# A change to a kernel

A Trainium2 kernel in raw Bass. Each change is traced through the code before it is run; then its result is given, and at the end why.

## The inputs

From the reference program:

~~~python
D_MODEL = 1024
BATCH = 1
SEQ = 512
DEPTH = 1
DEC_BATCH = 8
DEC_SEQ = 1
PAST_LEN = 4096
PAGE_SIZE = 128
MIX_WIDTH = D_MODEL
POOL_WIDTH = MIX_WIDTH // 2
POOL_WINDOWS = (2, 4, 8, 16)
POOL_GROUPS = len(POOL_WINDOWS)
POOL_GROUP_DIM = POOL_WIDTH // POOL_GROUPS
POOL_BUF = max(POOL_WINDOWS) - 1
SSD_WIDTH = MIX_WIDTH - POOL_WIDTH
SSD_HEAD_DIM = 64
SSD_HEADS = SSD_WIDTH // SSD_HEAD_DIM
SSD_GROUPS = 2
SSD_STATE = 64
SSD_CONV = 4
SSD_CHUNK = 128
SSD_BC = SSD_GROUPS * SSD_STATE
CONV_DIM = SSD_WIDTH + 2 * SSD_BC
IN_DIM = POOL_WIDTH + SSD_WIDTH + CONV_DIM + SSD_HEADS
N_EXPERT_GROUPS = 4
EXPERTS_PER_GROUP = 8
EXPERT_TOP_K = 2
EXPERT_FF = 256
PLE_DIM = 256
EPS = 1e-6
kernel_name = 'hybrid_pool_ssd_hmoe_step'
~~~

The reference program's inputs, by name, type and shape:

~~~text
x_prompt: float32 [1, 512, 1024]
x_sample: float32 [8, 1, 1024]
p_prompt: float32 [1, 1, 512, 256]
p_sample: float32 [1, 8, 1, 256]
state_pool: float32 [1, 8, 15, 512]
state_conv: float32 [1, 8, 3, 768]
state_ssm: float32 [1, 8, 8, 64, 64]
norm_mix: float32 [1, 1024]
w_in: float32 [1, 1024, 1800]
pool_lin_w: float32 [1, 4, 128, 128]
pool_lin_b: float32 [1, 4, 128]
pool_scale: float32 [1, 512]
conv_w: float32 [1, 4, 768]
conv_b: float32 [1, 768]
dt_bias: float32 [1, 8]
a_log: float32 [1, 8]
d_skip: float32 [1, 8]
ssd_norm: float32 [1, 512]
w_out: float32 [1, 1024, 1024]
norm_ffn: float32 [1, 1024]
router_grp_w: float32 [1, 1024, 4]
router_grp_b: float32 [1, 4]
router_exp_w: float32 [1, 1024, 32]
router_exp_b: float32 [1, 32]
exp_w_gate: float32 [1, 4, 8, 1024, 256]
exp_w_up: float32 [1, 4, 8, 1024, 256]
exp_w_down: float32 [1, 4, 8, 256, 1024]
norm_ple: float32 [1, 1024]
ple_gate_w: float32 [1, 1024, 1024]
ple_gate_b: float32 [1, 1024]
ple_proj_w: float32 [1, 256, 1024]
norm_final: float32 [1024]
~~~

## The kernel

This version passes the check below. Parts that the changes do not touch are left out, as marked.

~~~python
import concourse.bass as bass
from concourse import mybir
from contextlib import ExitStack
F32 = mybir.dt.float32
BF16 = mybir.dt.bfloat16
I32 = mybir.dt.int32
U32 = mybir.dt.uint32
ALU = mybir.AluOpType
ACT = mybir.ActivationFunctionType
AX = mybir.AxisListType
P = 128
D = 1024
KT = D // P
SEQ, NS = 512, 8
TOK = SEQ + NS
HALF = TOK // 2
NT = 5
ROWS = [128, 128, 128, 128, NS]
TAIL = [4, 0, 1, 2, 3]
ORDER = [0, 1, 4, 2, 3]
# ... lines 21 to 24 left out
PW, NG, WINS, BUF = 512, 4, (2, 4, 8, 16), 15
# ... lines 26 to 32 left out
S = 64
EXTRA = 2 * TOK // S
NB = NE + EXTRA
U = 4
NBT = NB + 2 * U
NP_ = NBT // 2
MAIN = NE // 2
NBX = NBT - NE
HEAD = 24
HP = HEAD // 2
NGU, NDN = 7, 5
EPS = 1e-6
def gu_slot(b):
    return (b + 4) % NGU if b < HEAD else (b - HEAD) % U
def dn_slot(b):
    return b % NDN if b < HEAD else (b - HEAD) % U
LOOP_GU = [sum(gu_slot(b) == s for b in range(HEAD)) for s in range(U)]
LOOP_DN = [sum(dn_slot(b) == s for b in range(HEAD)) for s in range(U)]
GU = KT * 2 * FF
DN = 2 * D
# ... lines 53 to 58 stand in the diff
    c = np.zeros((P, NCONST), np.float32)
    i = np.arange(P)
    c[:, C_ID:C_ID + P] = np.eye(P)
    c[:, C_CAUSAL:C_CAUSAL + P] = i[None, :] >= i[:, None]
    c[:, C_BEFORE:C_BEFORE + P] = i[:, None] < i[None, :]
    c[:, C_ONES:C_ONES + P] = 1
    c[:, C_I2:C_I2 + 64] = (i[:, None] % 64) == np.arange(64)[None, :]
    for g, w in enumerate(WINS):
        c[:, C_INV + 16 * g:C_INV + 16 * g + 16] = 1.0 / np.minimum(np.arange(16) + 1, w)
        for b in range(NS):
            for tau in range(BUF):
                c[b * BUF + tau, C_POOLSEL + 8 * g + b] = tau >= BUF + 1 - w
    c[:, C_IOTA:C_IOTA + S] = np.arange(S)
    for t in range(NT):
# ... lines 73 to 78 stand in the diff
            h[2 * t + p // 64, H_EXP + t * P + p] = 1
    for k in range(NH):
        h[k, H_ROW + k * P:H_ROW + (k + 1) * P] = 1
    return c, h
def build(nc, a, o):
    ctx = ExitStack()
    with ctx:
        def sem(name):
            return ctx.enter_context(nc.semaphore(name))
        class Steps:
            def __init__(self, eng, own):
                self.eng, self.own, self.n = eng, own, 0
            def __call__(self, ins):
                self.n += 1
                ins.then_inc(self.own, 1)
                self.eng.wait_ge(self.own, self.n)
        top = [0]
        def region(n):
# ... lines 97 to 118 left out
        mem = ctx.enter_context(nc.sbuf_tensor("mem", [P, top[0]], F32))
# ... lines 120 to 129 left out
        const = at(R_const, NCONST)
        ident = const[:, C_ID:C_ID + P]
        ones = const[:, C_ONES:C_ONES + P]
        eps = const[:, C_EPS:C_EPS + 1]
        h1 = at(R_x, NT, D)
# ... lines 135 to 152 left out
        junk = at(R_g, D)
# ... lines 154 to 184 left out
        uT = at(R_tb, 2, KT * P)
        posh = at(R_pos, 2 * NT, S)
        blkx = at(R_pos + 2 * NT * S, 2 * NT, NBX)
        G = at(R_g, 2, D)
        sg = mem[S:2 * S, R_act:R_act + 2 * FF].rearrange("p (a b) -> p a b", b=FF)
        act_tok = mem[S:2 * S, R_dt:R_dt + 2 * FF].rearrange("p (a b) -> p a b", b=FF)
        actT = at(R_actT, 2, 2 * S)
        ysb = at(R_row, 2, D)
        Yg = at(R_gu, 2 * NT, D)
        yout = at(R_gu + 2 * NT * D, NT, D)
        sm = [R_small]
        def small(*shape, rows=P):
            r = at(sm[0], *shape, rows=rows)
            n = 1
            for s in shape:
                n *= s
            sm[0] += n
            assert sm[0] <= R_small + 1184
# ... lines 203 to 209 stand in the diff
        te = small(NC_, NH)
        cd = small(NC_, NH)
        xcs = small(XT, NS, TAPS)
        cprod = stmp[:, 0, 0:XT * NS * TAPS].rearrange("p (m b k) -> p m b k", b=NS, k=TAPS)
        vs = v[:, :, BUF + SEQ:BUF + TOK]
        vsum = small(NG, NS)
        cst = small(XT, 11)
        vst = small(NG, 23)
        dx = small(4, NS + 1)
        ys = small(4, NS)
        h9 = small(NS + 1, rows=NH)
        hv = small(4, rows=NH)
        rbias = small(NL)
        w_rt = small(KT, NL)
        idle = small(8)
        g_ffn = vec[:, V_GFN:V_GFN + KT]
        ss0 = small(NT)
        wgt = small(NT, 2)
        t_sq = small(NT, 2)
        t_part = small(NT)
        f_sq = small(NT, 3)
        f_part = small(NT, 2)
# ... lines 232 to 295 left out
        own_act = sem("own_act")
# ... lines 297 to 312 left out
        s_rstd_u = sem("s_rstd_u")
# ... lines 314 to 328 left out
        s_convs_pre = sem("s_convs_pre")
        s_cst_T = sem("s_cst_T")
        s_cst_out = sem("s_cst_out")
        s_cst_ready = sem("s_cst_ready")
        s_diag_ready = sem("s_diag_ready")
        s_dt_exp = sem("s_dt_exp")
        s_dt_ln = sem("s_dt_ln")
        s_dt_neg = sem("s_dt_neg")
        s_dt_ready = sem("s_dt_ready")
        s_dt_u = sem("s_dt_u")
        s_dta_ready = sem("s_dta_ready")
        s_eE_done = sem("s_eE_done")
        s_eE_out = sem("s_eE_out")
        s_exp_a = sem("s_exp_a")
        s_f_T = sem("s_f_T")
        s_f_g = sem("s_f_g")
        s_f_gb = sem("s_f_gb")
        s_f_h2 = sem("s_f_h2")
# ... lines 347 to 355 stand in the diff
        s_gated = sem("s_gated")
        s_gn_done = sem("s_gn_done")
        s_gn_ln = sem("s_gn_ln")
        s_gn_out = sem("s_gn_out")
        s_h9_ready = sem("s_h9_ready")
        s_idle = sem("s_idle")
        s_inproj_done = sem("s_inproj_done")
        s_inproj_out = sem("s_inproj_out")
        s_lg_done = sem("s_lg_done")
        s_lg_out = sem("s_lg_out")
        s_m_ready = sem("s_m_ready")
        s_mixP_ready = sem("s_mixP_ready")
        s_mix_ready = sem("s_mix_ready")
        s_oh_ready = sem("s_oh_ready")
        s_outp_done = sem("s_outp_done")
        s_outp_out = sem("s_outp_out")
        s_pads = sem("s_pads")
# ... lines 373 to 379 stand in the diff
        s_rt_ready = sem("s_rt_ready")
        s_samp_done = sem("s_samp_done")
        s_scan1_done = sem("s_scan1_done")
        s_scan1_out = sem("s_scan1_out")
        s_seg_exp = sem("s_seg_exp")
        s_sg_ready = sem("s_sg_ready")
        s_sq_out = sem("s_sq_out")
        s_states_T = sem("s_states_T")
        s_states_in = sem("s_states_in")
        s_te_in = sem("s_te_in")
        s_te_ready = sem("s_te_ready")
        s_uT_ready = sem("s_uT_ready")
        s_uTr_done = sem("s_uTr_done")
        s_uTr_out = sem("s_uTr_out")
        s_u_ready = sem("s_u_ready")
        s_up_done = sem("s_up_done")
        s_vst_ready = sem("s_vst_ready")
        s_xdtE_ready = sem("s_xdtE_ready")
# ... lines 398 to 417 left out
        def _(sp):
# ... lines 419 to 422 left out
            sp.dma_start(const, a["consts"]).then_inc(ld_const, 16)
            for t in range(NT):
                src = a["x_prompt"][0, t * P:(t + 1) * P, :] if t < 4 else a["x_sample"][:, 0, :]
                sp.dma_start(h1[0:ROWS[t], t, :], src).then_inc(ld_x[t], 16)
# ... lines 427 to 503 left out
            for t in TAIL:
                sp.dma_start(Yg[0:ROWS[t], 2 * t:2 * t + 2, :],
                             y_dram[2 * t * P:2 * (t * P + ROWS[t]), :].rearrange("(p k) n -> p k n", k=2)
                             ).then_inc(yg_full[t], 16)
            for i, t in enumerate(TAIL):
                rows = ROWS[t]
# ... lines 510 to 512 left out
                dst = o["y_p"][0, t * P:(t + 1) * P, :] if t < 4 else o["y_s"][:, 0, :]
                sp.dma_start(dst, yout[0:rows, t, :]).then_inc(st_out, 16)
            t = TAIL[NT - 1]
            for h in (1, 0):
                if h == 0:
                    sp.wait_ge(s_f_ya, 1)
                hh = slice(h * 512, (h + 1) * 512)
                sp.dma_start(o["y_p"][0, t * P:(t + 1) * P, hh], yout[:, t, hh]).then_inc(st_out, 16)
# ... lines 521 to 525 left out
        def _(pe):
            def transpose(dst, src, n):
                return pe.transpose(dst, src, ident[0:n, 0:n])
# ... lines 529 to 560 left out
            for t in range(NT):
                R = ROWS[t]
# ... lines 563 to 576 left out
            for g in range(NG):
                ins = pe.matmul(PS[7][:, 256 + g * NS:256 + (g + 1) * NS], spool[:, g * P:(g + 1) * P],
                                const[0:NS * BUF, C_POOLSEL + 8 * g:C_POOLSEL + 8 * g + 8], start=True, stop=True)
# ... lines 580 to 658 left out
            def mix_col(k, t):
                R = ROWS[t]
                return v[:, k, BUF + t * P:BUF + t * P + R] if k < NG else mixT[:, k, t * P:t * P + R]
            def out_product(i, h, k):
                return pe.matmul(PS[OUT_BANKS[i][h]][:, :], mix_col(k, ORDER[i]), w_out[:, k, h * 512:(h + 1) * 512],
# ... lines 664 to 715 left out
            def h_rows(i, half):
                t = ORDER[i]
                R = ROWS[t]
# ... lines 719 to 721 left out
                for q in range(4):
                    k = 4 * half + q
                    ins = transpose(PS[4 + half][:, q * P:q * P + R], h1[0:R, t, k * P:(k + 1) * P], R)
                ins.then_inc(s_uTr_done, 1)
            def route(i):
                R = ROWS[ORDER[i]]
# ... lines 728 to 751 left out
            def fill_slots(i):
                pe.wait_ge(s_pos_ready, i + 1)
                for k in range(2):
                    j = 2 * ORDER[i] + k
                    choice = oh[:, ORDER[i], k * NE:(k + 1) * NE].rearrange("p (b q) -> p q b", q=2)
# ... lines 757 to 769 left out
            def pleproj(j):
                t, h = TAIL[j // 2], j % 2
                R = ROWS[t]
# ... lines 773 to 886 left out
            def h2_rows(i):
                t = TAIL[i]
                R = ROWS[t]
                for half in range(2):
# ... lines 891 to 893 left out
                    for q in range(4):
                        k = 4 * half + q
                        ins = transpose(PS[6 + half][:, q * P:q * P + R], h1[0:R, t, k * P:(k + 1) * P], R)
# ... lines 897 to 913 left out
                    w = 512 // parts
                    for q in range(parts):
                        for k in range(KT):
                            ins = pe.matmul(PS[4 if q else 2 * (i % 2) + h][:, 0:w], uTr[:, i % 2, k * P:(k + 1) * P],
                                            w_ple[:, k, h * 512 + q * w:h * 512 + (q + 1) * w], start=(k == 0), stop=(k == KT - 1))
                        ins.then_inc(s_f_g, 1)
                    if h == 0 and i + 1 < NT:
                        h2_rows(i + 1)
            for j in range(2 * NT - 2):
                pleproj(j)
            h2_rows(0)
            gate_samples()
            for j in range(2 * NT - 2, 2 * NT):
                pleproj(j)
            for i in range(1, NT):
                gates(i)
        @block.scalar
        def _(act):
# ... lines 932 to 945 stand in the diff
            act.dma_start(h9[:, NS:NS + 1], a["d_skip"].rearrange("a h -> h a")).then_inc(ld_hv, 16)
            act.dma_start(w_lin, a["pool_lin_w"][0].rearrange("g c d -> c g d")).then_inc(ld_lin, 16)
            act.dma_start(w_rt, a["rt"]).then_inc(ld_rt, 16)
            act.dma_start(rbias, a["rb"].to_broadcast((P, NL))).then_inc(ld_rt, 16)
            def out(j):
                kind, m, _, n = COLS[j]
                a0, b0 = PS[2 * (j % 2)], PS[2 * (j % 2) + 1]
                cut = SEQ - HALF
                act.wait_ge(s_inproj_done, j + 1)
                if kind == "xbc":
                    A(xbc[:, m, 3:3 + HALF], a0[:, 0:HALF], ACT.Copy)
                    A(xbc[:, m, 3 + HALF:3 + SEQ], b0[:, 0:cut], ACT.Copy)
                    A(xcs[:, m, :, 3], b0[:, cut:HALF], ACT.Copy).then_inc(s_inproj_out, 1)
                elif kind == "dt":
                    for q in range(4):
                        ins = A(dtw[0][:, q * (TOK // 4):(q + 1) * (TOK // 4)], a0[32 * q:32 * q + n, 0:TOK // 4],
                                ACT.Identity, bias=hv[:, 0:1])
                    ins.then_inc(s_inproj_out, 1)
# ... lines 964 to 1005 left out
            for t in range(4):
                act.wait_ge(s_eE_done, t + 1)
                A(eE[:, t, :], PS[4 + t][:, :], ACT.Exp).then_inc(s_eE_out, 1)
            out(J_Z + 3)
            for t in range(4):
                act.wait_ge(s_gated, t + 1)
                A(zs[:, t, 0:SEQ], y[:, t, :], ACT.Square)
                A(zs[:, t, SEQ:TOK], ys[:, t, :], ACT.Square).then_inc(s_sq_out, 1)
            for g in range(2):
                act.wait_ge(s_gn_done, g + 1)
                for h in range(2):
                    A(rsg[:, g, h * HALF:(h + 1) * HALF], PS[2 * g + h][:, 0:HALF], ACT.Ln,
                      bias=eps, scale=1.0 / (2 * P)).then_inc(s_gn_ln, 1)
            act.wait_ge(s_gn_ln, 4)
            for g in range(2):
                A(rsg[:, g, :], rsg[:, g, :], ACT.Exp, scale=-0.5).then_inc(s_gn_out, 1)
            act.wait_ge(st_fin, 16)
            def half_square(i, h):
# ... lines 1024 to 1036 stand in the diff
                act.wait_ge(s_rstd_u, i + 1)
                if i >= 2:
                    act.wait_ge(u_stored[i % 2], 16 * (i // 2))
                A(row[0:R, i % 2, :], h1[0:R, t, :], ACT.Copy, scale=rstd[0:R, 5 + t:6 + t]).then_inc(s_u_ready, 1)
                act.wait_ge(s_u_ready, i + 1)
                act.dma_start(u_dram[t * P:t * P + R, :], row[0:R, i % 2, :]).then_inc(u_stored[i % 2], 16)
            for i in range(NT):
                half_square(i, 0)
                if i == NT - 1:
                    store_row(i - 1)
                half_square(i, 1)
                if i != NT - 2:
                    store_row(i)
            act.wait_ge(s_rt_a, 1)
            step(A(ex4, ex4, ACT.Exp))
            A(e21, e21, ACT.Exp).then_inc(s_rt_b, 1)
            def silu_gate(s):
                A(sg[:, s % 2, :], PS[0][0:S, 0:FF], ACT.Silu).then_inc(s_sg_ready, 1)
            def take_y(s):
# ... lines 1056 to 1068 left out
            with act.Fori(0, n) as i:
                for s in range(U):
                    act.wait_ge(s_up_done, i * U + (HEAD + s + 1))
                    silu_gate(s)
                    act.wait_ge(s_Y_ready, i * U + (HEAD + s))
                    if s % 2:
                        act.wait_ge(y_written[s // 2], i * 16 + 16 * (HP // 2))
                    take_y((s - 1) % 4)
            act.wait_ge(s_Y_ready, n * U + HEAD)
            take_y(3)
            def pp_out(j):
                t, h = TAIL[j // 2], j % 2
                R = ROWS[t]
                act.wait_ge(s_pp_done, j + 1)
                A(pp[t][0:R, h * 512:(h + 1) * 512], PS[PP_BANKS[j]][0:R, :], ACT.Copy).then_inc(s_pp_out, 1)
            def norm_h2(i):
                t = TAIL[i]
                R = ROWS[t]
# ... lines 1087 to 1097 stand in the diff
                t = TAIL[i]
                lo, hi = pieces(i)[j]
                gate = Yg[0:ROWS[t], 2 * t, lo:hi]
                act.wait_ge(s_f_gb, 2 * i + j + 1)
                A(gate, gate, ACT.Sigmoid).then_inc(s_f_sig, 1)
            def square_h3(i, j):
                t = TAIL[i]
# ... lines 1105 to 1158 stand in the diff
            step = Steps(pool, own_pool)
            pool.dma_start(sconv, a["state_conv"][0].rearrange("b r c -> (b r) c")).then_inc(ld_state_c, 16)
            pool.dma_start(spool, a["state_pool"][0].rearrange("b r c -> (b r) c")).then_inc(ld_state_p, 16)
# ... lines 1162 to 1167 stand in the diff
            pool.wait_ge(s_states_in, 1)
            for g in range(NG):
                src = v[:, g, :]
                for q in range(g + 1):
                    dst = win[q % 2][:, 0:SEQ + BUF]
                    sh = 1 << q
                    lo = 2 * sh - 1
                    step(pool.tensor_tensor(dst[:, lo:], src[:, lo:SEQ + BUF], src[:, lo - sh:SEQ + BUF - sh], ALU.add))
                    src = dst
                first, rest = src[:, BUF:BUF + 16], src[:, BUF + 16:BUF + SEQ]
                pool.tensor_tensor(first, first, const[:, C_INV + 16 * g:C_INV + 16 * g + 16], ALU.mult)
                pool.tensor_scalar(rest, rest, 1.0 / WINS[g], None, ALU.mult)
                step(pool.tensor_tensor(vsum[:, g, :], vsum[:, g, :], vs[:, g, :], ALU.add))
                step(pool.tensor_scalar(vsum[:, g, :], vsum[:, g, :], 1.0 / WINS[g], None, ALU.mult))
                pool.tensor_tensor(vs[:, g, :], vsum[:, g, :], vs[:, g, :], ALU.subtract)
                step(pool.tensor_tensor(v[:, g, BUF:BUF + SEQ], src[:, BUF:BUF + SEQ], v[:, g, BUF:BUF + SEQ], ALU.subtract))
                if g == 0:
                    pool.tensor_copy(idle[:, 4:5], idle[:, 1:2]).then_inc(s_vst_ready, 1)
                pool.tensor_copy(idle[:, 3:4], idle[:, 2:3]).then_inc(s_m_ready, 1)
                pool.wait_ge(s_m_ready, g + 1)
            pool.wait_ge(s_inproj_out, XT)
            pool.tensor_copy(cst[:, :, 0:3], xbc[:, :, SEQ:SEQ + 3])
            pool.tensor_copy(cst[:, :, 3:11], xcs[:, :, :, 3]).then_inc(s_cst_ready, 1)
            pool.wait_ge(s_scan1_out, 17)
            pool.wait_ge(ld_hs, 64)
            def bn(view):
                return view.rearrange("p (b n) -> p b n", n=NST)
            for t in range(4):
                step(pool.tensor_tensor(bn(hs[:, t]), bn(hs[:, t]), dx[:, t, 0:NS].unsqueeze(2).to_broadcast((P, NS, NST)), ALU.mult))
                step(pool.tensor_tensor(bn(stmp[:, 0]), bn(BC[:, t // 2]), xdtT[:, t, SEQ:TOK].unsqueeze(2).to_broadcast((P, NS, NST)), ALU.mult))
                step(pool.tensor_tensor(hs[:, t], hs[:, t], stmp[:, 0], ALU.add))
                if t >= 1:
# ... lines 1200 to 1206 stand in the diff
            pool.wait_ge(u_stored[1], 32)
            def idle_step(before):
                pool.wait_ge(s_idle, before)
                pool.tensor_tensor(idle[:, 0:1], idle[:, 1:2], idle[:, 2:3], ALU.add).then_inc(s_idle, 1)
            pool.tensor_tensor(idle[:, 0:1], idle[:, 1:2], idle[:, 2:3], ALU.add).then_inc(s_idle, 1)
            def gather(q, idx):
                pool.indirect_dma_start(G[:, q, :], None, u_dram, bass.IndirectOffsetOnAxis(ap=idx, axis=0),
                                        bounds_check=TOK - 1, oob_is_err=False).then_inc(g_full[q], 16)
            def scatter(q, idx):
                pool.indirect_dma_start(y_dram, bass.IndirectOffsetOnAxis(ap=idx, axis=0), ysb[:, q, :], None,
                                        bounds_check=2 * TOK - 1, oob_is_err=False).then_inc(y_written[q], 16)
            for p in range(2):
                gather(p, idx_all[:, p:p + 1])
            for p in range(HP + 1):
                if p >= 2:
                    pool.wait_ge(s_ysb_free, 2 * p - 2)
                    scatter(p % 2, out_all[:, p - 2:p - 1])
                pool.wait_ge(s_T_done, 2 * p + 2)
                pool.wait_ge(g_full[p % 2], 16 * (p // 2 + 1))
                gather(p % 2, idx_all[:, p + 2:p + 3])
            pool.wait_ge(s_rt_ready, 1)
            n = pool.value_load(nloop[0:1, 0:1], min_val=(NE - HEAD) // U, max_val=(NB - HEAD) // U)
            with pool.Fori(0, n) as i:
                for q in range(2):
                    pool.wait_ge(s_ysb_free, i * U + (HEAD + 2 * q))
                    idle_step(i * 12 + (6 * q + 1))
                    pool.tensor_copy(out_i[q][:, :], out_all[:, bass.ds(i * 2 + (HP - 1 + q), 1)]).then_inc(s_idle, 1)
                    idle_step(i * 12 + (6 * q + 3))
                    scatter((q + 1) % 2, out_i[q][:, 0:1])
                    pool.wait_ge(s_T_done, i * U + (HEAD + 2 + 2 * q + 2))
                    pool.wait_ge(g_full[(q + 1) % 2], i * 16 + 16 * ((HP + 1 + q) // 2 + 1))
                    idle_step(i * 12 + (6 * q + 4))
                    pool.tensor_copy(idx_i[q][:, :], idx_all[:, bass.ds(i * 2 + (HP + 3 + q), 1)]).then_inc(s_idle, 1)
                    idle_step(i * 12 + (6 * q + 6))
                    gather((q + 1) % 2, idx_i[q][:, 0:1])
            pool.wait_ge(s_ysb_free, n * U + HEAD)
            idle_step(n * 12 + 1)
# ... lines 1244 to 1249 stand in the diff
            tt, ts, stt = dve.tensor_tensor, dve.tensor_scalar, dve.scalar_tensor_tensor
            def last(ins, signal, count):
                ins.then_inc(signal, 1)
                dve.wait_ge(signal, count)
            def tiles(bank, n=4):
                return bank.rearrange("p (c l) -> p c l", l=bank.shape[1] // n)
            def gains(col, k, n, m):
                return vec[:, col + k:col + k + n].unsqueeze(2).to_broadcast((P, n, m))
            dve.wait_ge(ld_vec, 16)
            for k in range(KT):
                if k % 4 == 0:
                    dve.wait_ge(ld_xT[k // 4], 16)
                ts(xg[:, k, :], xg[:, k, :], vec[:, V_MIX + k:V_MIX + k + 1], None, ALU.mult).then_inc(s_xg_ready, 1)
            dve.wait_ge(ld_const, 16)
# ... lines 1264 to 1270 stand in the diff
            last(dve.tensor_copy(rstd_b[:, SEQ:TOK], PS[5][:, 0:NS]), s_rb_out, 1)
            def take_v(j):
                banks = [(0, 1), (2, 3), (6, 7), (4, 5)][j]
                dve.wait_ge(s_inproj_done, j + 1)
                for h in range(2):
                    hh = slice(h * HALF, (h + 1) * HALF)
                    ins = tt(v[:, j, BUF + h * HALF:BUF + (h + 1) * HALF], PS[banks[h]][:, 0:HALF], rstd_b[:, hh], ALU.mult)
                ins.then_inc(s_v_out, 1)
            take_v(0)
            take_v(1)
            dve.wait_ge(s_xg_ready, KT)
            for k in range(KT):
                ins = tt(aT[:, k, :], xg[:, k, :], rstd_b, ALU.mult)
            ins.then_inc(s_aT_ready, 1)
            take_v(2)
            take_v(3)
            dve.wait_ge(s_pads, 1)
            for m in range(XT):
# ... lines 1289 to 1307 left out
            last(ts(u, e, 1.0, None, ALU.add), s_dt_u, 1)
            step(stt(neg, u, -1.0, e, ALU.add, ALU.subtract))
            step(dve.reciprocal(dt, u))
# ... lines 1311 to 1316 left out
            last(ts(dta, dt, hv[:, 3:4], None, ALU.mult), s_dta_ready, 1)
# ... lines 1318 to 1320 left out
            last(ins, s_dt_ready, 1)
            dve.wait_ge(s_conv_out, XT + 1)
            i2 = const[:, C_I2:C_I2 + NST].unsqueeze(1).to_broadcast((P, NS, NST))
# ... lines 1324 to 1333 left out
            for t in range(4):
                dve.wait_ge(s_scan1_done, t + 1)
                for h in range(2):
                    hh = slice(h * HALF, (h + 1) * HALF)
                    ins = tt(xdtT[:, t, hh], PS[4 + 2 * (t % 2) + h][:, 0:HALF], xc[:, t, hh], ALU.mult)
# ... lines 1339 to 1343 left out
            causal = const[:, C_CAUSAL:C_CAUSAL + P].unsqueeze(1).to_broadcast((P, NC_, P))
# ... lines 1345 to 1369 left out
            def head_scores(h):
                dve.wait_ge(s_seg_exp, h + 1)
                last(tt(M[:, h, :], seg[:, h % 2, :], Gm[:, h // 4, :], ALU.mult), s_M_ready, h + 1)
# ... lines 1373 to 1390 left out
            last(dve.tensor_copy(H[:, 0, :], PS[4][:, :]), s_S_out, 1)
            for c in range(1, NC_):
# ... lines 1393 to 1395 left out
                last(tt(H[:, c, :], H[:, c, :], PS[4 + c][:, :], ALU.add), s_S_out, c + 1)
            dve.wait_ge(s_eE_out, 4)
            for t in range(4):
# ... lines 1399 to 1405 left out
                last(tt(eE[:, t, P:SEQ], PS[4 + t][:, P:SEQ], eE[:, t, P:SEQ], ALU.mult), s_Y_out, t + 1)
# ... lines 1407 to 1411 left out
                last(tt(ys[:, t, :], ys[:, t, :], zs[:, t, SEQ:TOK], ALU.mult), s_gated, t + 1)
# ... lines 1413 to 1417 left out
            def residual(i, h):
                t = ORDER[i]
                R = ROWS[t]
                dve.wait_ge(s_outp_done, 2 * i + h + 1)
                if t < 4:
                    hh = slice(h * 512, (h + 1) * 512)
                    ins = tt(h1[0:R, t, hh], PS[OUT_BANKS[i][h]][:, :], h1[0:R, t, hh], ALU.add)
                else:
                    for q in range(2 * h, 2 * h + 2):
                        qq = slice(q * (D // 4), (q + 1) * (D // 4))
                        ins = tt(h1[0:R, t, qq], PS[OUT_BANKS[i][h]][32 * q:32 * q + NS, 0:D // 4], h1[0:R, t, qq], ALU.add)
                ins.then_inc(s_outp_out, 1)
            def take_rows(bank, slot, R, half, gain_col, signal):
                tt(uTr[:, slot, :].rearrange("p (k c) -> p k c", c=P)[:, 4 * half:4 * half + 4, 0:R],
                   tiles(bank[:, :])[:, :, 0:R], gains(gain_col, 4 * half, 4, R), ALU.mult).then_inc(signal, 1)
            def take_h(i, half):
                if i >= 2:
                    dve.wait_ge(s_lg_done, i - 1)
                dve.wait_ge(s_uTr_done, 2 * i + half + 1)
                take_rows(PS[4 + half], i % 2, ROWS[ORDER[i]], half, V_FFN, s_uTr_out)
            iota = const[:, C_IOTA:C_IOTA + NE]
            iota_s = const[:, C_IOTA:C_IOTA + S]
# ... lines 1440 to 1447 stand in the diff
                t = ORDER[i]
                R = ROWS[t]
                step(dve.max(gmax[:, t, :], L[:, t, 0:8]))
                step(dve.max_index(gidx[:, t, :], gmax[:, t, :], L[:, t, 0:8]))
                step(dve.tensor_copy(gf[:, t:t + 1], gidx[:, t, 0:1]))
                step(ts(m4[:, t, :], iota[:, 0:4], gf[:, t:t + 1], None, ALU.is_equal))
                t48 = tmp[:, t, 0:NE].rearrange("p (g e) -> p g e", g=4)
                step(tt(t48, L[:, t, 8:NL].rearrange("p (g e) -> p g e", g=4),
                        m4[:, t, :].unsqueeze(2).to_broadcast((P, 4, 8)), ALU.mult))
                step(dve.tensor_reduce(es[:, t, :], t48.rearrange("p g e -> p e g"), AX.X, ALU.add))
                step(dve.max(ev[:, t, :], es[:, t, :]))
                step(dve.max_index(eidx[:, t, :], ev[:, t, :], es[:, t, :]))
                step(dve.tensor_copy(eid[:, t, :], eidx[:, t, 0:2]))
                step(stt(eid[:, t, :], gf[:, t:t + 1].to_broadcast((P, 2)), 8.0, eid[:, t, :], ALU.mult, ALU.add))
                step(tt(oh[0:R, t, :].rearrange("p (k e) -> p k e", e=NE), iota[0:R, :].unsqueeze(1).to_broadcast((R, 2, NE)),
                        eid[0:R, t, :].unsqueeze(2).to_broadcast((R, 2, NE)), ALU.is_equal))
                tt(ohs[:, i * NE:(i + 1) * NE], oh[:, t, 0:NE], oh[:, t, NE:2 * NE], ALU.add).then_inc(s_oh_ready, 1)
            def rank(i):
                t = ORDER[i]
# ... lines 1467 to 1471 left out
                for k in range(2):
                    j = 2 * t + k
                    ins = ts(posh[:, j, :], iota_s, rk[:, t, k:k + 1], const[:, C_TOKID + j:C_TOKID + j + 1],
# ... lines 1475 to 1480 left out
            dve.tensor_copy(bef, const[:, C_BEFORE:C_BEFORE + P])
# ... lines 1482 to 1525 left out
            last(ts(ovn, PS[7][:, NT * NE:(NT + 1) * NE], float(S - 1), None, ALU.add), s_cnt_taken, 1)
# ... lines 1527 to 1546 left out
            tt(blkx, blkx, const[:, C_TOKID:C_TOKID + 2 * NT].unsqueeze(2).to_broadcast((P, 2 * NT, NBX)), ALU.mult
# ... lines 1548 to 1551 left out
            step(dve.reciprocal(wgt[:, :, 0], gw))
# ... lines 1553 to 1592 left out
                    dve.wait_ge(s_sg_ready, i * U + (HEAD + s + 1))
                    gate_act(s)
                    dve.wait_ge(s_T_done, i * U + (HEAD + s + 3))
                    take_pair((s // 2 + 1) % 2, s % 2)
                    dve.wait_ge(s_actT_done, i * U + (HEAD + s + 1))
                    take_act(s)
            def combine(i):
                t = TAIL[i]
                R = ROWS[t]
                dve.wait_ge(yg_full[t], 16)
                for h in range(2):
                    hh = slice(h * 512, (h + 1) * 512)
                    half = h1[0:R, t, hh]
                    step(stt(half, Yg[0:R, 2 * t, hh], wgt[0:R, t, 0:1], half, ALU.mult, ALU.add))
                    stt(half, Yg[0:R, 2 * t + 1, hh], wgt[0:R, t, 1:2], half, ALU.mult, ALU.add).then_inc(s_f_h2, 1)
            def take_h2_rows(i):
                if i >= 2:
                    dve.wait_ge(s_f_g, 2 * (i - 1))
# ... lines 1611 to 1627 stand in the diff
                else:
                    for q in range(2 * j, 2 * j + 2):
                        qq = slice(q * (D // 4), (q + 1) * (D // 4))
                        ins = stt(Yg[0:NS, 2 * t, qq], PS[0][32 * q:32 * q + NS, 0:D // 4], scale, bple[0:NS, qq], ALU.mult, ALU.add)
                ins.then_inc(s_f_gb, 1)
            def apply_gate(i, j):
                t = TAIL[i]
                R = ROWS[t]
                lo, hi = pieces[j] if i == NT - 1 else (512 * j, 512 * j + 512)
                gate = Yg[0:R, 2 * t, lo:hi]
                dve.wait_ge(s_f_sig, 2 * i + j + 1)
                step(tt(gate, gate, pp[t][0:R, lo:hi], ALU.mult))
                last(tt(h1[0:R, t, lo:hi], h1[0:R, t, lo:hi], gate, ALU.add), s_f_h3, 2 * i + j + 1)
            def finish(i):
# ... lines 1642 to 1695 stand in the diff
        "exp_w_gate", "exp_w_up", "exp_w_down", "ple_gate_w", "ple_gate_b", "ple_proj_w", "norm_final"]
_OUTS = [("y_p", (1, SEQ, D)), ("y_s", (NS, 1, D)), ("pool_p", (1, 1, BUF, PW)), ("conv_p", (1, 1, TAPS - 1, CONV)),
         ("ssm_p", (1, 1, NH, HD, NST)), ("pool_s", (1, NS, BUF, PW)), ("conv_s", (1, NS, TAPS - 1, CONV)),
         ("ssm_s", (1, NS, NH, HD, NST))]
def kernel(**inputs):
    import numpy as np
    import concourse.bacc as bacc
    from concourse.bass_utils import run_bass_kernel_spmd
    nc = bacc.Bacc("TRN2", target_bir_lowering=False, num_devices=1, dynamic_dma_scratch_size=4096)
    arrays = {f"in_{name}": np.ascontiguousarray(inputs[name]) for name in _INS}
    for name in ("exp_w_gate", "exp_w_up", "exp_w_down"):
        w = arrays[f"in_{name}"]
        arrays[f"in_{name}"] = w.reshape(NE, w.shape[3], w.shape[4])
    x = np.concatenate([inputs["x_prompt"][0], inputs["x_sample"][:, 0]])
    arrays["in_xT"] = np.ascontiguousarray(x.reshape(TOK, KT, P).transpose(2, 1, 0))
    w = inputs["w_in"][0].reshape(KT, P, IN_DIM).transpose(1, 0, 2)
    for name, lo, hi in [("w_v", 0, PW), ("w_x", 2 * PW, IN_DIM), ("w_z", PW, 2 * PW)]:
        arrays[f"in_{name}"] = np.ascontiguousarray(w[:, :, lo:hi])
# ... lines 1714 to 1733 left out
~~~

## The check

Each version is built for the chip and then run in the instruction-level simulator with its race detector on. The run must end, and the outputs must be finite and agree with the reference within bounds. A version can fail by a data race, a semaphore race, a deadlock, NaN or inf, wrong values, a read of memory that it has not written, or a refusal by the build. The simulator fills memory that was never written with NaN and refuses most reads of bytes that still belong to an earlier tile.

## Change 1, to the kernel above

~~~diff
--- before.py
+++ after.py
@@ -53,6 +53,7 @@
 V_MIX, V_PB, V_PS, V_CW, V_CB, V_SN, V_FFN, V_PLE, V_GFN, NV = 0, 8, 12, 16, 40, 46, 50, 58, 66, 74
 C_ID, C_CAUSAL, C_BEFORE, C_ONES, C_I2, C_INV, C_POOLSEL, C_IOTA, C_TOKID, C_EPS = (
     0, 128, 256, 384, 512, 576, 640, 672, 736, 746)
+C_POWER = C_EPS + 1
 NCONST = 752
 H_EXP, H_ROW, NHEAD = 0, 512, 1536
 def shape_constants(np):
@@ -73,6 +74,7 @@
         for k in range(2):
             c[:, C_TOKID + 2 * t + k] = 2 * (t * P + i) + k - EMPTY
     c[:, C_EPS] = EPS
+    c[:, C_POWER] = -0.5
     h = np.zeros((NH, NHEAD), np.float32)
     for t in range(4):
         for p in range(P):
@@ -203,7 +205,6 @@
             return r
         vec = small(NV)
         ss = small(24)
-        rms_ = small(24)
         rstd = small(24)
         acsT = small(NC_, NH)
         RL = small(NC_, NH)
@@ -347,9 +348,9 @@
         s_f_h3 = sem("s_f_h3")
         s_f_r2 = sem("s_f_r2")
         s_f_rstd = sem("s_f_rstd")
+        s_f_sq3 = sem("s_f_sq3")
         s_f_sig = sem("s_f_sig")
         s_f_ya = sem("s_f_ya")
-        s_f_r3 = sem("s_f_r3")
         s_f_vT = sem("s_f_vT")
         s_f_y = sem("s_f_y")
         s_fin_out = sem("s_fin_out")
@@ -373,7 +374,7 @@
         s_pool_done = sem("s_pool_done")
         s_pp_done = sem("s_pp_done")
         s_pp_out = sem("s_pp_out")
-        s_r_rstd = sem("s_r_rstd")
+        s_squares = sem("s_squares")
         s_rstd_x = sem("s_rstd_x")
         s_rt_a = sem("s_rt_a")
         s_rt_b = sem("s_rt_b")
@@ -932,14 +933,13 @@
             step = Steps(act, own_act)
             A = act.activation
             act.dma_start(vec, a["vec"]).then_inc(ld_vec, 16)
-            def rms(t, src, j, squares, ready):
-                R = ROWS[t]
-                step(A(squares[0:R, :], src, ACT.Square, accum_out=ss[0:R, j:j + 1]))
-                A(rms_[0:R, j:j + 1], ss[0:R, j:j + 1], ACT.Sqrt, bias=eps[0:R, :], scale=1.0 / D).then_inc(ready, 1)
+            root_d = 1.0 / D ** 0.5
             act.wait_ge(ld_const, 16)
             for t in range(NT):
                 act.wait_ge(ld_x[t], 16)
-                rms(t, h1[0:ROWS[t], t, :], t, junk, s_rstd_x)
+                A(junk[0:ROWS[t], :], h1[0:ROWS[t], t, :], ACT.Square, scale=root_d,
+                  accum_out=ss[0:ROWS[t], t:t + 1]).then_inc(s_squares, 1)
+                act.wait_ge(s_squares, t + 1)
             act.dma_start(headc, a["heads"]).then_inc(ld_head, 16)
             act.dma_start(hv[:, 0:1], a["dt_bias"].rearrange("a h -> h a")).then_inc(ld_hv, 16)
             act.dma_start(hv[:, 1:2], a["a_log"].rearrange("a h -> h a")).then_inc(ld_hv, 16)
@@ -1024,13 +1024,14 @@
                 t = ORDER[i]
                 R = ROWS[t]
                 act.wait_ge(s_outp_out, 2 * i + h + 1)
-                step(A(junk[0:R, h * 512:(h + 1) * 512], h1[0:R, t, h * 512:(h + 1) * 512], ACT.Square,
-                       accum_out=ss[0:R, 5 + 2 * i + h:6 + 2 * i + h]))
+                squares = A(junk[0:R, h * 512:(h + 1) * 512], h1[0:R, t, h * 512:(h + 1) * 512], ACT.Square, scale=root_d,
+                            accum_out=ss[0:R, 5 + 2 * i + h:6 + 2 * i + h])
                 if h == 0:
-                    step(A(ss0[0:R, i:i + 1], ss[0:R, 5 + 2 * i:6 + 2 * i], ACT.Identity, bias=eps[0:R, :], scale=1.0 / D))
+                    step(squares)
+                    step(A(ss0[0:R, i:i + 1], ss[0:R, 5 + 2 * i:6 + 2 * i], ACT.Identity, bias=eps[0:R, :]))
                 else:
-                    A(rms_[0:R, 5 + t:6 + t], ss[0:R, 6 + 2 * i:7 + 2 * i], ACT.Sqrt, bias=ss0[0:R, i:i + 1], scale=1.0 / D
-                      ).then_inc(s_r_rstd, 1)
+                    squares.then_inc(s_squares, 1)
+                    act.wait_ge(s_squares, NT + i + 1)
             def store_row(i):
                 t = ORDER[i]
                 R = ROWS[t]
@@ -1087,11 +1088,11 @@
                 for h in range(2):
                     hh = slice(h * 512, (h + 1) * 512)
                     act.wait_ge(s_f_h2, 2 * i + h + 1)
-                    step(A(yout[0:R, t, hh], h1[0:R, t, hh], ACT.Square, accum_out=t_sq[0:R, i, h:h + 1]))
+                    squares = A(yout[0:R, t, hh], h1[0:R, t, hh], ACT.Square, scale=root_d, accum_out=t_sq[0:R, i, h:h + 1])
                     if h == 0:
-                        step(A(t_part[0:R, i:i + 1], t_sq[0:R, i, 0:1], ACT.Identity, bias=eps[0:R, :], scale=1.0 / D))
-                A(rms_[0:R, 10 + t:11 + t], t_sq[0:R, i, 1:2], ACT.Sqrt, bias=t_part[0:R, i:i + 1], scale=1.0 / D
-                  ).then_inc(s_f_rstd, 1)
+                        step(squares)
+                        step(A(t_part[0:R, i:i + 1], t_sq[0:R, i, 0:1], ACT.Identity, bias=eps[0:R, :]))
+                squares.then_inc(s_squares, 1)
             def pieces(i):
                 return [(0, 512), (512, 1024)] if i < NT - 1 else [(0, 512), (512, 768), (768, 1024)]
             def sigmoid(i, j):
@@ -1105,54 +1106,41 @@
                 R = ROWS[t]
                 lo, hi = pieces(i)[j]
                 act.wait_ge(s_f_h3, 2 * i + j + 1)
-                step(A(Yg[0:R, 2 * t + 1, lo:hi], h1[0:R, t, lo:hi], ACT.Square, accum_out=f_sq[0:R, i, j:j + 1]))
+                squares = A(Yg[0:R, 2 * t + 1, lo:hi], h1[0:R, t, lo:hi], ACT.Square, scale=root_d,
+                            accum_out=f_sq[0:R, i, j:j + 1])
                 if j < len(pieces(i)) - 1:
-                    step(A(f_part[0:R, i, j:j + 1], f_sq[0:R, i, j:j + 1], ACT.Identity, scale=1.0 / D,
+                    step(squares)
+                    step(A(f_part[0:R, i, j:j + 1], f_sq[0:R, i, j:j + 1], ACT.Identity,
                            bias=f_part[0:R, i, j - 1:j] if j else eps[0:R, :]))
-            def root_h3(i):
-                t = TAIL[i]
-                R = ROWS[t]
-                j = len(pieces(i)) - 1
-                A(rms_[0:R, 15 + t:16 + t], f_sq[0:R, i, j:j + 1], ACT.Sqrt, bias=f_part[0:R, i, j - 1:j], scale=1.0 / D
-                  ).then_inc(s_f_r2, 1)
+                else:
+                    squares.then_inc(s_f_sq3, 1)
             for j in range(2 * NT - 2):
                 pp_out(j)
-            A(rms_[:, 20:21], eps, ACT.Sqrt)
+            A(t_sq[:, 0, 0:1], eps, ACT.Sigmoid)
             norm_h2(0)
             norm_h2(1)
             for j in range(2 * NT - 2, 2 * NT):
                 pp_out(j)
-            for i in range(2, NT):
-                norm_h2(i)
+            norm_h2(2)
             sigmoid(0, 0)
             sigmoid(0, 1)
+            norm_h2(3)
             sigmoid(1, 0)
             square_h3(0, 0)
             square_h3(0, 1)
-            sigmoid(1, 1)
-            sigmoid(2, 0)
-            square_h3(1, 0)
-            square_h3(1, 1)
-            sigmoid(2, 1)
-            sigmoid(3, 0)
-            square_h3(2, 0)
-            square_h3(2, 1)
-            for i in range(3):
-                root_h3(i)
-            sigmoid(3, 1)
-            square_h3(3, 0)
-            square_h3(3, 1)
-            sigmoid(4, 0)
-            root_h3(3)
-            square_h3(4, 0)
-            sigmoid(4, 1)
+            norm_h2(4)
+            for i in range(1, NT):
+                sigmoid(i, 1)
+                if i + 1 < NT:
+                    sigmoid(i + 1, 0)
+                square_h3(i, 0)
+                if i + 1 < NT:
+                    square_h3(i, 1)
             sigmoid(4, 2)
-            A(rms_[:, 20:21], eps, ACT.Sqrt)
             square_h3(4, 1)
             square_h3(4, 2)
-            root_h3(4)
             t = TAIL[NT - 1]
-            act.wait_ge(s_f_r3, 1)
+            act.wait_ge(s_f_r2, NT)
             A(yout[:, t, 0:512], yout[:, t, 0:512], ACT.Copy, scale=rstd[:, 15 + t:16 + t]).then_inc(s_f_ya, 1)
         @block.gpsimd
         def _(pool):
@@ -1162,6 +1150,13 @@
             step(pool.memset(idle[:, :], 0.0))
             pool.memset(xbc[:, :, 0:TAPS - 1], 0.0)
             pool.memset(v[:, :, 0:BUF], 0.0).then_inc(s_pads, 1)
+            def inverse_root(R, dst, mean, part, ready):
+                step(pool.tensor_tensor(mean, mean, part, ALU.add))
+                pool.tensor_tensor(rstd[0:R, dst:dst + 1], mean, const[0:R, C_POWER:C_POWER + 1], ALU.pow).then_inc(ready, 1)
+            for t in range(NT):
+                R = ROWS[t]
+                pool.wait_ge(s_squares, t + 1)
+                inverse_root(R, t, ss[0:R, t:t + 1], eps[0:R, :], s_rstd_x)
             pool.wait_ge(s_v_out, NG)
             pool.tensor_copy(vst[:, :, 0:BUF], v[:, :, SEQ:SEQ + BUF])
             step(pool.tensor_copy(vst[:, :, BUF:23], vs))
@@ -1200,7 +1195,10 @@
                     pool.wait_ge(s_ys_out, t)
                 pool.tensor_tensor(stmp[:, 1], hs[:, t], BC[:, 2 + t // 2], ALU.mult).then_inc(s_samp_done, 1)
             pool.wait_ge(st_fin, 16)
-            pool.wait_ge(s_r_rstd, NT)
+            for i in range(NT):
+                R = ROWS[ORDER[i]]
+                pool.wait_ge(s_squares, NT + i + 1)
+                inverse_root(R, 5 + ORDER[i], ss[0:R, 6 + 2 * i:7 + 2 * i], ss0[0:R, i:i + 1], s_rstd_u)
             step(pool.memset(G, 0.0))
             pool.wait_ge(s_tab_ready, 1)
             pool.wait_ge(u_stored[0], 48)
@@ -1244,6 +1242,15 @@
             pool.tensor_copy(out_i[0][:, :], out_all[:, bass.ds(n * 2 + (HP - 1), 1)]).then_inc(s_idle, 1)
             idle_step(n * 12 + 3)
             scatter(1, out_i[0][:, 0:1])
+            for i in range(NT):
+                R = ROWS[TAIL[i]]
+                pool.wait_ge(s_squares, 2 * NT + i + 1)
+                inverse_root(R, 10 + TAIL[i], t_sq[0:R, i, 1:2], t_part[0:R, i:i + 1], s_f_rstd)
+            for i in range(NT):
+                R = ROWS[TAIL[i]]
+                j = 2 if i == NT - 1 else 1
+                pool.wait_ge(s_f_sq3, i + 1)
+                inverse_root(R, 15 + TAIL[i], f_sq[0:R, i, j:j + 1], f_part[0:R, i, j - 1:j], s_f_r2)
         @block.vector
         def _(dve):
             step = Steps(dve, own_dve)
@@ -1264,7 +1271,6 @@
             for t in range(NT):
                 R = ROWS[t]
                 dve.wait_ge(s_rstd_x, t + 1)
-                step(dve.reciprocal(rstd[0:R, t:t + 1], rms_[0:R, t:t + 1]))
                 ts(rdiag[0:R, t, 0:R], ident[0:R, 0:R], rstd[0:R, t:t + 1], None, ALU.mult).then_inc(s_rdiag_ready, 1)
             dve.wait_ge(s_rb_done, 1)
             dve.tensor_copy(rstd_b[:, 0:SEQ], PS[4][:, :])
@@ -1440,8 +1446,7 @@
             def take_logits(i):
                 t = ORDER[i]
                 R = ROWS[t]
-                dve.wait_ge(s_r_rstd, i + 1)
-                last(dve.reciprocal(rstd[0:R, 5 + t:6 + t], rms_[0:R, 5 + t:6 + t]), s_rstd_u, i + 1)
+                dve.wait_ge(s_rstd_u, i + 1)
                 dve.wait_ge(s_lg_done, i + 1)
                 last(stt(L[0:R, t, :], PS[6][0:R, i * NL:(i + 1) * NL], rstd[0:R, 5 + t:6 + t], rbias[0:R, :], ALU.mult, ALU.add), s_lg_out, i + 1)
             def choose(i):
@@ -1611,17 +1616,13 @@
                 for half in range(2):
                     dve.wait_ge(s_f_T, 2 * i + half + 1)
                     take_rows(PS[6 + half], i % 2, ROWS[TAIL[i]], half, V_PLE, s_f_vT)
-            def inverse(i):
-                t = TAIL[i]
-                R = ROWS[t]
-                dve.wait_ge(s_f_rstd, i + 1)
-                step(dve.reciprocal(rstd[0:R, 10 + t:11 + t], rms_[0:R, 10 + t:11 + t]))
             pieces = [(0, 512), (512, 768), (768, 1024)]
             def gate_sum(i, j):
                 t = TAIL[i]
                 R = ROWS[t]
                 scale = rstd[0:R, 10 + t:11 + t]
                 lo, hi = pieces[j] if i == NT - 1 else (512 * j, 512 * j + 512)
+                dve.wait_ge(s_f_rstd, i + 1)
                 dve.wait_ge(s_f_g, 2 * i + j + 1)
                 if t < 4:
                     ins = stt(Yg[:, 2 * t, lo:hi], PS[2 * (i % 2) + j if j < 2 else 4][:, 0:hi - lo], scale, bple[:, lo:hi], ALU.mult, ALU.add)
@@ -1642,54 +1643,48 @@
                 t = TAIL[i]
                 R = ROWS[t]
                 dve.wait_ge(s_f_r2, i + 1)
-                step(dve.reciprocal(rstd[0:R, 15 + t:16 + t], rms_[0:R, 15 + t:16 + t]))
                 stt(yout[0:R, t, :], h1[0:R, t, :], rstd[0:R, 15 + t:16 + t], bfin[0:R, :], ALU.mult, ALU.mult).then_inc(s_f_y, 1)
             combine(0)
             combine(1)
             take_h2_rows(0)
             take_h2_rows(1)
-            inverse(0)
             combine(2)
             dve.wait_ge(ld_bias, 32)
             gate_sum(0, 0)
             gate_sum(0, 1)
-            inverse(1)
             combine(3)
             gate_sum(1, 0)
+            apply_gate(0, 0)
+            apply_gate(0, 1)
             take_h2_rows(2)
             combine(4)
-            inverse(2)
             gate_sum(1, 1)
-            inverse(3)
-            apply_gate(0, 0)
-            apply_gate(0, 1)
+            apply_gate(1, 0)
+            finish(0)
             gate_sum(2, 0)
             take_h2_rows(3)
-            apply_gate(1, 0)
             apply_gate(1, 1)
             gate_sum(2, 1)
-            inverse(4)
+            apply_gate(2, 0)
+            finish(1)
             gate_sum(3, 0)
             take_h2_rows(4)
-            apply_gate(2, 0)
             apply_gate(2, 1)
             gate_sum(3, 1)
-            for i in range(3):
-                finish(i)
             apply_gate(3, 0)
+            finish(2)
             apply_gate(3, 1)
             gate_sum(4, 0)
             apply_gate(4, 0)
             finish(3)
+            t = TAIL[NT - 1]
             gate_sum(4, 1)
-            t = TAIL[NT - 1]
             tt(yout[:, t, 0:512], h1[:, t, 0:512], bfin[:, 0:512], ALU.mult)
+            gate_sum(4, 2)
             apply_gate(4, 1)
-            gate_sum(4, 2)
             apply_gate(4, 2)
             step(tt(yout[:, t, 512:1024], h1[:, t, 512:1024], bfin[:, 512:1024], ALU.mult))
             dve.wait_ge(s_f_r2, NT)
-            last(dve.reciprocal(rstd[:, 15 + t:16 + t], rms_[:, 15 + t:16 + t]), s_f_r3, 1)
             ts(yout[:, t, 512:1024], yout[:, t, 512:1024], rstd[:, 15 + t:16 + t], None, ALU.mult).then_inc(s_f_y, 1)
 _INS = ["x_prompt", "x_sample", "state_pool", "state_conv", "state_ssm", "pool_lin_w",
         "dt_bias", "a_log", "d_skip", "w_out",
~~~

### Trace

1. The hunks, in order.
- Constants: column `C_POWER` = 747 holds -0.5; `NCONST` stays 752.
- `rms_` goes. `s_r_rstd` and `s_f_r3` go; `s_squares` and `s_f_sq3` arrive.
- Scalar: `Square` takes `scale=root_d`, every `Sqrt` goes, and increments move to `s_squares`. The tail is reordered, and the warm-up becomes `A(t_sq[:, 0, 0:1], eps, ACT.Sigmoid)`.
- GpSimd: `inverse_root` appears in four loops (rstd columns 0-4, 5-9, 10-14, 15-19).
- Vector: the reciprocals go, `gate_sum` waits `s_f_rstd`, and the tail is reordered.

2. Arithmetic. `root_d` = 1/32, so the sum of (x/32)^2 is sum/1024, the mean. The first-half part is mean + eps by `Identity` with bias eps. GpSimd adds the second half and raises to -0.5, giving 1/sqrt(mean + eps). For the first norm the part is `eps` itself. The last tail tile has three pieces: f_part[0] = f0 + eps, f_part[1] = f1 + f_part[0], then f_sq[2] + f_part[1]. All four norms keep their values.

3. Operands of `inverse_root`. All are [R,1] fp32 in SBUF; nothing is in PSUM, so the GpSimd ban on PSUM is respected. The add is stepped through `own_pool` before the pow reads `mean`. `C_POWER` fits: `C_TOKID` ends at 746, eps is 746, power is 747. The Trainium skill does not say whether GpSimd takes a pow there; no printed rule refuses it. `const` is loaded before use because scalar waits `ld_const` before its first `s_squares` increment.

4. Counts of `s_squares`. Only scalar increments it: 1-5 first norm, 6-10 in `half_square(i, 1)`, 11-15 in `norm_h2`. GpSimd waits t+1, NT+i+1 and 2*NT+i+1, matching i = 0, 2 and 4 as 1/3/5, 6/8/10 and 11/13/15. Each part column is stepped before the square carrying the increment, so GpSimd's read of `ss0` or `t_part` is ordered.

5. Could the first loops deadlock? GpSimd does columns 0-4 before `s_v_out`, while vector needs `s_rstd_x` for `rdiag` before `take_v`; that order works. In the second loop GpSimd comes after `st_fin`, as scalar does. `store_row(i)` waits `s_rstd_u` i+1, given after s_squares 6+i, already issued. `store_row(3)` follows `half_square(4, 0)`, which waits a residual; the vector lines ordering residuals and `take_logits` are partly left out, but vector now produces none of `s_rstd_u`.

6. `junk` and `G` share `R_g`. `step(pool.memset(G, 0.0))` follows the wait for s_squares 10, and the h=0 squares are stepped before that, so the old `s_r_rstd` ordering is replaced.

7. Tail, first trips. Vector runs combine 0, 1, take 0, 1, combine 2, then gate_sum(0,0), which needs s_f_rstd 1 from norm_h2(0). Scalar runs norms 0, 1, 2, sigmoid(0,0), (0,1), norm 3 (combine 3 precedes gate_sum(1,0)), sigmoid(1,0), squares of tile 0, norm 4. Vector's apply(0,0), (0,1) need sigmoids already possible, and combine(4) follows, releasing norm 4.

8. finish(0) needs s_f_r2 1, yet GpSimd must first complete all five `s_f_rstd` trips, up to s_squares 15. Norm 4 needs only combine(4) and the tile 0 squares, all earlier in vector order. No cycle here.

9. Middle and last. apply(1,1) needs sigmoid(1,1), gb 4, issued. sigmoid(2,0) needs gb 5, given before apply(1,1). finish(1) needs square_h3(1,1), h3 4. finish(2) needs h3 6. sigmoid(4,0) needs gb 9, after apply(3,1), and scalar's tile 3 squares follow it; finish(3) comes after gate_sum(4,0). sigmoid(4,2) needs gb 11, given before apply(4,1). `s_f_sq3` reaches 5 at square_h3(4,2). The h3 order is 1 to 11 without gaps, so each `last` count fits.

10. Does the moved `s_f_rstd` wait still cover readers? `gate_sum` reads `scale` right after it. The last tile's `tt(yout[:, t, 0:512])` overwrites scalar's square scratch; gate_sum(4,0) has waited s_f_rstd 5, which implies that square completed. Scalar's final in-place copy waits s_f_r2 5, reached through s_f_h3 11, later than the `tt` in vector's FIFO.

11. The warm-up. `A(t_sq[:, 0, 0:1], eps, ACT.Sigmoid)` writes a column which norm_h2(0) writes again as `accum_out=t_sq[0:R, i, h:h + 1]` with i=0, h=0, R=8. Between them stands only `act.wait_ge(s_f_h2, 1)`, a vector increment independent of the warm-up. Is this write after write a race? Both writers are ScalarE, whose queue the Trainium skill's PSUM page gives as strict FIFO. FIFO dispatch is not a completion claim, though the first write is one element wide and the second lands at the end of a 512-element pass. The value read is then the square, stepped before `t_part` reads it. The old scratch column 20 was private, so this overlap is new; elsewhere scalar waits before reusing `junk`. A detector demanding an explicit wait here would report it.

12. Removed waits: vector's steps on the reciprocals went with their consumers, now ordered by `s_rstd_x`, `s_rstd_u`, `s_f_rstd` and `s_f_r2`. `s_f_r3` is replaced by scalar's own wait on `s_f_r2`.

13. Weighing. No deadlock, wrong value or unwritten read follows from the printed lines. The riskiest new access is the double write of `t_sq` column 0; same-queue order and the later step give the reader the right value. GpSimd's pow comes second. The forecast is a pass, with a data race on that column the main alternative.

Verdict before the run: it passes the check (chance of passing: 60 in 100).

### Result

The version failed with a data race.

~~~text
RaceCondition: Single-core race (core 0)
WRITE(mem) without proper synchronization with prior op WRITE(mem) which is Activation instruction #219, but this WRITE is only synchronized with Activation instructions through #214.
Prior Instruction I-2849 : ACT Activation out=[dt.float32@mem_set+52816:[[56088, 128], [1, 1]]] in=[dt.float32@mem_set+746:[[56088, 128], [1, 1]], 0, 1, 0] func=ActivationFunctionType.Sigmoid 
Current Instruction I-2851 : ACT Activation wait:S[s_f_h2]>=1 out=[dt.float32@mem_set+20208:[[56088, 8], [1, 512]], dt.float32@mem_set+52816:[[56088, 8], [1, 1]]] in=[dt.float32@mem_set+4848:[[56088, 8], [1, 512]], 0, 0.03125, 0] func=ActivationFunctionType.Square  update:S[own_act]++1
~~~

## Trying a fix

Step 11 found it. Prior I-2849 is the warm-up `Sigmoid` into `t_sq[:, 0, 0:1]` at 52816; current I-2851 is `norm_h2(0)`'s first `Square`, whose accumulator output starts there with 8 rows. Its `s_f_h2` wait orders nothing of ScalarE beyond #214. The warm-up needs its own completion wait.

~~~diff
--- before.py
+++ after.py
@@ -1117,5 +1117,5 @@
             for j in range(2 * NT - 2):
                 pp_out(j)
-            A(t_sq[:, 0, 0:1], eps, ACT.Sigmoid)
+            step(A(t_sq[:, 0, 0:1], eps, ACT.Sigmoid))
             norm_h2(0)
             norm_h2(1)
~~~

`step` puts an `own_act` increment on the warm-up and waits for it before `norm_h2(0)`, so the two writes are ordered. `Steps` raises its count with the increment, and later steps follow; no space is added. The printed waits order the other tail scratch, and the last square of each tile reaches its reader through `s_squares` or `s_f_sq3`. A second fault in the reordered tail, hidden by the first, is the main remaining risk, so a pass is likely. Chance of passing: 87 in 100.

The patched version passed the check.

The run confirms that the wait closes the race and that no second fault lay behind it for this check; the patched version was not run on a chip. The patch cures the fault: the two writes of the column are now ordered. The first `Square` now starts only after the warm-up has completed, and every other part of the change is kept. Another mend would give the warm-up a column with no other printed use, such as `rstd[:, 20:21]`; the lines left out would have to be searched for uses of it first.

## Why change 1 failed

The rule is the check's own, shown by its message: two writes of the same bytes by two ScalarE instructions need, before the second, a wait or an explicit drain that implies the first has completed. In the passing kernel the warm-up wrote column 20 of `rms_`. The only other printed write of that column is the second `A(rms_[:, 20:21], eps, ACT.Sqrt)` late in the tail, and many stepped Activation instructions, each with its wait, stand between the two.

Harm on a chip is unclear. The Trainium skill's PSUM page gives ScalarE's queue as strict FIFO, and the second write comes from a pass over 512 elements, so a wrong value is unlikely.

The trace in hindsight. Step 11 visited the right lines and named both writers, the shared column and the wait that does not help, `act.wait_ge(s_f_h2, 1)`. It then leaned on "the first write is one element wide and the second lands at the end of a 512-element pass". That is timing, not order, and the step itself had said "FIFO dispatch is not a completion claim".

Step 13 turned this into a pass because "same-queue order and the later step give the reader the right value". The check asks whether the two accesses are ordered, not which value survives, and the `step` on the square comes after the second write.

The printed `Steps` class shows the habit that the warm-up lacked: it increments `own_act` and waits for it even between two Activation instructions.

Step 13's second worry, the GpSimd `ALU.pow`, stands unchanged in the patched version, so it was no fault for this check.

To carry over. When a scratch or warm-up write is moved into a live buffer, look for a wait that implies its completion before the next write of those bytes on the same engine; a wait on a later instruction of that engine can serve, as it did between the two old warm-ups. FIFO issue and a wait on another engine's unrelated semaphore do not supply one for this detector.
